# Earlier high and low splitting of the diff_out weight units, spread over the Pool and Vector streams around the differential-attention setup

A Trainium2 kernel in raw Bass, reviewed for correctness before it was run.

## The reference

~~~python
import jax, jax.numpy as jnp
from jax import lax
import numpy as np
D_MODEL = 1024
BATCH = 1
SEQ = 256
DEPTH = 2
N_A_LAYERS = DEPTH // 2
N_B_LAYERS = DEPTH - N_A_LAYERS
NSA_HEADS = 16
NSA_HEAD_DIM = D_MODEL // NSA_HEADS
NSA_KV_GROUPS = 2
NSA_HEADS_PER_GROUP = NSA_HEADS // NSA_KV_GROUPS
NSA_KV_WIDTH = NSA_KV_GROUPS * NSA_HEAD_DIM
NSA_GATE_WIDTH = 3 * NSA_HEADS
NSA_IN_WIDTH = D_MODEL + 6 * NSA_KV_WIDTH + NSA_GATE_WIDTH
CMP_BLOCK = 32
CMP_STRIDE = 16
CMP_MLP_HIDDEN = 128
SLC_BLOCK = 64
SLC_TOPK = 16
WINDOW = 512
NSA_Q_BLOCK = 64
FORCE_BONUS = 1000.0
DIFF_HEADS = 8
DIFF_HEAD_DIM = D_MODEL // (2 * DIFF_HEADS)
DIFF_V_DIM = 2 * DIFF_HEAD_DIM
DIFF_Q_BLOCK = 128
ROPE_THETA = 500000.0
ROPE_FRACTION = 4
D_FF = 2816
DEEPNORM_ALPHA = (2 * DEPTH) ** 0.25
DEEPNORM_BETA = (8 * DEPTH) ** -0.25
NORM_EPS = 1e-5
NEG = -1e30
kernel_name = 'yoco_nsa_diffattn_macaron_deepnorm'
def partial_rope(x, positions):
    d = x.shape[-1]
    r = d // ROPE_FRACTION
    half = r // 2
    inv = ROPE_THETA ** (-jnp.arange(half, dtype=jnp.float32) * 2.0 / r)
    ang = positions.astype(jnp.float32)[:, None] * inv[None, :]
    cos = jnp.cos(ang)[:, None, :].astype(x.dtype)
    sin = jnp.sin(ang)[:, None, :].astype(x.dtype)
    x1 = x[..., :half]
    x2 = x[..., half:r]
    return jnp.concatenate([x1 * cos - x2 * sin, x1 * sin + x2 * cos, x[..., r:]], axis=-1)
def layer_norm(x, g, b):
    xf = x.astype(jnp.float32)
    mu = jnp.mean(xf, axis=-1, keepdims=True)
    var = jnp.mean(jnp.square(xf - mu), axis=-1, keepdims=True)
    return ((xf - mu) * lax.rsqrt(var + NORM_EPS) * g + b).astype(x.dtype)
def rms_norm(x, g):
    xf = x.astype(jnp.float32)
    return (xf * lax.rsqrt(jnp.mean(jnp.square(xf), axis=-1, keepdims=True) + NORM_EPS) * g).astype(x.dtype)
def post_norm(x, f, g, b):
    return layer_norm(DEEPNORM_ALPHA * x + f, g, b)
def swiglu(x, w_gate, w_up, w_down):
    return (jax.nn.silu(x @ w_gate) * (x @ w_up)) @ w_down
def compress(k, pos_emb, w1, b1, w2):
    B, S, G, Dh = k.shape
    n_c = (S - CMP_BLOCK) // CMP_STRIDE + 1
    idx = np.arange(n_c)[:, None] * CMP_STRIDE + np.arange(CMP_BLOCK)[None, :]
    blocks = k[:, idx] + pos_emb[:, None, :]
    blocks = jnp.swapaxes(blocks, 2, 3).reshape(B, n_c, G, CMP_BLOCK * Dh)
    return jax.nn.gelu(blocks @ w1 + b1) @ w2
def cmp_to_slc_matrix(n_c, n_sel):
    c0 = np.arange(n_c)[:, None] * CMP_STRIDE
    s0 = np.arange(n_sel)[None, :] * SLC_BLOCK
    ov = np.minimum(c0 + CMP_BLOCK, s0 + SLC_BLOCK) - np.maximum(c0, s0)
    return (np.clip(ov, 0, None) / CMP_BLOCK).astype(np.float32)
def nsa_mixer(x, w_in, pos_k, w1_k, b1_k, w2_k, pos_v, w1_v, b1_v, w2_v, w_out, positions):
    B, S, _ = x.shape
    H, G, Hg, Dh = NSA_HEADS, NSA_KV_GROUPS, NSA_HEADS_PER_GROUP, NSA_HEAD_DIM
    QB = NSA_Q_BLOCK
    proj = x @ w_in
    cuts = [int(c) for c in np.cumsum([D_MODEL] + [NSA_KV_WIDTH] * 6)]
    q, kc, vc, ks, vs, kw, vw, gates = jnp.split(proj, cuts, axis=-1)
    q = q.reshape(B, S, H, Dh) * (Dh ** -0.5)
    q_rot = partial_rope(q, positions)
    kv = lambda t: t.reshape(B, S, G, Dh)
    k_cmp = compress(kv(kc), pos_k, w1_k, b1_k, w2_k)
    v_cmp = compress(kv(vc), pos_v, w1_v, b1_v, w2_v)
    n_c = k_cmp.shape[1]
    n_sel = S // SLC_BLOCK
    k_blocks = partial_rope(kv(ks), positions).reshape(B, n_sel, SLC_BLOCK, G, Dh).transpose(0, 3, 1, 2, 4)
    v_blocks = kv(vs).reshape(B, n_sel, SLC_BLOCK, G, Dh).transpose(0, 3, 1, 2, 4)
    pad = ((0, 0), (WINDOW, 0), (0, 0), (0, 0))
    kw_pad = jnp.pad(partial_rope(kv(kw), positions), pad)
    vw_pad = jnp.pad(kv(vw), pad)
    cmp_end = jnp.asarray(np.arange(n_c) * CMP_STRIDE + CMP_BLOCK - 1)
    overlap = jnp.asarray(cmp_to_slc_matrix(n_c, n_sel))
    k_top = min(SLC_TOPK, n_sel)
    nqb = S // QB
    bi = jnp.arange(B)[:, None, None, None]
    gi = jnp.arange(G)[None, None, :, None]
    blk = jnp.arange(n_sel)
    def to_blocks(t):
        return jnp.moveaxis(t.reshape(B, nqb, QB, G, Hg, Dh), 1, 0)
    def step(args):
        qc, qr, i = args
        t = i * QB + jnp.arange(QB)
        vis = cmp_end[None, :] <= t[:, None]
        s = jnp.einsum('bqghd,bcgd->bqghc', qc, k_cmp).astype(jnp.float32)
        s = jnp.where(vis[None, :, None, None, :], s, NEG)
        p_cmp = jax.nn.softmax(s, axis=-1) * jnp.any(vis, axis=-1)[None, :, None, None, None]
        o_cmp = jnp.einsum('bqghc,bcgd->bqghd', p_cmp.astype(v_cmp.dtype), v_cmp)
        cur = t // SLC_BLOCK
        imp = jnp.einsum('bqghc,cn->bqgn', p_cmp, overlap)
        forced = (blk[None] == 0) | (blk[None] == cur[:, None]) | (blk[None] == cur[:, None] - 1)
        valid = blk[None] <= cur[:, None]
        imp = jnp.where(valid[None, :, None, :], imp + jnp.where(forced, FORCE_BONUS, 0.0)[None, :, None, :], NEG)
        _, sel = lax.top_k(imp, k_top)
        k_sel = k_blocks[bi, gi, sel]
        v_sel = v_blocks[bi, gi, sel]
        key_pos = sel[..., None] * SLC_BLOCK + jnp.arange(SLC_BLOCK)
        ok = key_pos <= t[None, :, None, None, None]
        s = jnp.einsum('bqghd,bqgnkd->bqghnk', qr, k_sel).astype(jnp.float32)
        s = jnp.where(ok[:, :, :, None], s, NEG)
        p = jax.nn.softmax(s.reshape(s.shape[:4] + (-1,)), axis=-1).reshape(s.shape)
        o_slc = jnp.einsum('bqghnk,bqgnkd->bqghd', p.astype(v_sel.dtype), v_sel)
        start = i * QB
        k_win = lax.dynamic_slice_in_dim(kw_pad, start, QB + WINDOW, axis=1)
        v_win = lax.dynamic_slice_in_dim(vw_pad, start, QB + WINDOW, axis=1)
        kpos = start - WINDOW + jnp.arange(QB + WINDOW)
        okw = (kpos[None] <= t[:, None]) & (kpos[None] > t[:, None] - WINDOW) & (kpos[None] >= 0)
        s = jnp.einsum('bqghd,bkgd->bqghk', qr, k_win).astype(jnp.float32)
        s = jnp.where(okw[None, :, None, None, :], s, NEG)
        p = jax.nn.softmax(s, axis=-1)
        o_win = jnp.einsum('bqghk,bkgd->bqghd', p.astype(v_win.dtype), v_win)
        return o_cmp, o_slc, o_win
    outs = lax.map(step, (to_blocks(q), to_blocks(q_rot), jnp.arange(nqb)))
    o_cmp, o_slc, o_win = [jnp.moveaxis(o, 0, 1).reshape(B, S, H, Dh) for o in outs]
    g = jax.nn.sigmoid(gates.reshape(B, S, 3, H))[..., None]
    o = g[:, :, 0] * o_cmp + g[:, :, 1] * o_slc + g[:, :, 2] * o_win
    return o.reshape(B, S, D_MODEL) @ w_out
def shared_kv(x, w_kv, positions):
    B, S, _ = x.shape
    k, v = jnp.split(x @ w_kv, [D_MODEL], axis=-1)
    k = k.reshape(B, S, 2, DIFF_HEADS, DIFF_HEAD_DIM)
    k1 = partial_rope(k[:, :, 0], positions)
    k2 = partial_rope(k[:, :, 1], positions)
    return k1, k2, v.reshape(B, S, DIFF_HEADS, DIFF_V_DIM)
def diff_mixer(x, k1, k2, v, w_q, lq1, lk1, lq2, lk2, subln_g, w_out, positions, lambda_init):
    B, S, _ = x.shape
    H, Dh, QB = DIFF_HEADS, DIFF_HEAD_DIM, DIFF_Q_BLOCK
    q = (x @ w_q).reshape(B, S, 2, H, Dh) * (Dh ** -0.5)
    q1 = partial_rope(q[:, :, 0], positions)
    q2 = partial_rope(q[:, :, 1], positions)
    lam = (jnp.exp(jnp.sum(lq1.astype(jnp.float32) * lk1.astype(jnp.float32)))
           - jnp.exp(jnp.sum(lq2.astype(jnp.float32) * lk2.astype(jnp.float32))) + lambda_init)
    nqb = S // QB
    to_blocks = lambda t: jnp.moveaxis(t.reshape(B, nqb, QB, H, Dh), 1, 0)
    kpos = jnp.arange(S)
    def step(args):
        q1b, q2b, i = args
        t = i * QB + jnp.arange(QB)
        mask = (kpos[None, :] <= t[:, None])[None, None]
        def attn_map(qb, k):
            s = jnp.einsum('bqhd,bkhd->bhqk', qb, k).astype(jnp.float32)
            return jax.nn.softmax(jnp.where(mask, s, NEG), axis=-1)
        a = attn_map(q1b, k1) - lam * attn_map(q2b, k2)
        return jnp.einsum('bhqk,bkhe->bqhe', a.astype(v.dtype), v)
    o = lax.map(step, (to_blocks(q1), to_blocks(q2), jnp.arange(nqb)))
    o = jnp.moveaxis(o, 0, 1).reshape(B, S, H, DIFF_V_DIM)
    o = rms_norm(o, subln_g) * (1.0 - lambda_init)
    return o.reshape(B, S, D_MODEL) @ w_out
def setup_inputs(seed: int = 0) -> dict:
    key = jax.random.key(seed)
    ks = jax.random.split(key, 32)
    f32 = jnp.float32
    nrm = lambda k, shape, scale: jax.random.normal(k, shape, f32) * scale
    D, F, Dh = D_MODEL, D_FF, NSA_HEAD_DIM
    L_flat = CMP_BLOCK * Dh
    return {
        'x': nrm(ks[0], (BATCH, SEQ, D), 1.0),
        'ffn1_w_gate': nrm(ks[1], (DEPTH, D, F), D ** -0.5),
        'ffn1_w_up': nrm(ks[2], (DEPTH, D, F), D ** -0.5),
        'ffn1_w_down': nrm(ks[3], (DEPTH, F, D), F ** -0.5 * DEEPNORM_BETA),
        'ffn2_w_gate': nrm(ks[4], (DEPTH, D, F), D ** -0.5),
        'ffn2_w_up': nrm(ks[5], (DEPTH, D, F), D ** -0.5),
        'ffn2_w_down': nrm(ks[6], (DEPTH, F, D), F ** -0.5 * DEEPNORM_BETA),
        'ln_g': 1.0 + nrm(ks[7], (DEPTH, 3, D), 0.02),
        'ln_b': nrm(ks[8], (DEPTH, 3, D), 0.02),
        'a_w_in': nrm(ks[9], (N_A_LAYERS, D, NSA_IN_WIDTH), D ** -0.5),
        'a_cmp_pos_k': nrm(ks[10], (N_A_LAYERS, CMP_BLOCK, Dh), 0.02),
        'a_cmp_w1_k': nrm(ks[11], (N_A_LAYERS, L_flat, CMP_MLP_HIDDEN), L_flat ** -0.5),
        'a_cmp_b1_k': nrm(ks[12], (N_A_LAYERS, CMP_MLP_HIDDEN), 0.02),
        'a_cmp_w2_k': nrm(ks[13], (N_A_LAYERS, CMP_MLP_HIDDEN, Dh), CMP_MLP_HIDDEN ** -0.5),
        'a_cmp_pos_v': nrm(ks[14], (N_A_LAYERS, CMP_BLOCK, Dh), 0.02),
        'a_cmp_w1_v': nrm(ks[15], (N_A_LAYERS, L_flat, CMP_MLP_HIDDEN), L_flat ** -0.5),
        'a_cmp_b1_v': nrm(ks[16], (N_A_LAYERS, CMP_MLP_HIDDEN), 0.02),
        'a_cmp_w2_v': nrm(ks[17], (N_A_LAYERS, CMP_MLP_HIDDEN, Dh), CMP_MLP_HIDDEN ** -0.5),
        'a_w_out': nrm(ks[18], (N_A_LAYERS, D, D), D ** -0.5 * DEEPNORM_BETA),
        'b_w_kv_shared': nrm(ks[19], (D, 2 * D), D ** -0.5),
        'b_w_q': nrm(ks[20], (N_B_LAYERS, D, D), D ** -0.5),
        'b_lambda_q1': nrm(ks[21], (N_B_LAYERS, DIFF_HEAD_DIM), 0.1),
        'b_lambda_k1': nrm(ks[22], (N_B_LAYERS, DIFF_HEAD_DIM), 0.1),
        'b_lambda_q2': nrm(ks[23], (N_B_LAYERS, DIFF_HEAD_DIM), 0.1),
        'b_lambda_k2': nrm(ks[24], (N_B_LAYERS, DIFF_HEAD_DIM), 0.1),
        'b_subln_g': 1.0 + nrm(ks[25], (N_B_LAYERS, DIFF_V_DIM), 0.02),
        'b_w_out': nrm(ks[26], (N_B_LAYERS, D, D), D ** -0.5 * DEEPNORM_BETA),
    }
def reference(x, ffn1_w_gate, ffn1_w_up, ffn1_w_down, ffn2_w_gate, ffn2_w_up, ffn2_w_down,
              ln_g, ln_b, a_w_in, a_cmp_pos_k, a_cmp_w1_k, a_cmp_b1_k, a_cmp_w2_k,
              a_cmp_pos_v, a_cmp_w1_v, a_cmp_b1_v, a_cmp_w2_v, a_w_out,
              b_w_kv_shared, b_w_q, b_lambda_q1, b_lambda_k1, b_lambda_q2, b_lambda_k2,
              b_subln_g, b_w_out):
    S = x.shape[1]
    positions = jnp.arange(S)
    k1 = k2 = v = None
    for layer in range(DEPTH):
        x = post_norm(x, 0.5 * swiglu(x, ffn1_w_gate[layer], ffn1_w_up[layer], ffn1_w_down[layer]),
                      ln_g[layer, 0], ln_b[layer, 0])
        if layer < N_A_LAYERS:
            mix = nsa_mixer(x, a_w_in[layer], a_cmp_pos_k[layer], a_cmp_w1_k[layer], a_cmp_b1_k[layer],
                            a_cmp_w2_k[layer], a_cmp_pos_v[layer], a_cmp_w1_v[layer], a_cmp_b1_v[layer],
                            a_cmp_w2_v[layer], a_w_out[layer], positions)
        else:
            j = layer - N_A_LAYERS
            lambda_init = 0.8 - 0.6 * float(np.exp(-0.3 * layer))
            mix = diff_mixer(x, k1, k2, v, b_w_q[j], b_lambda_q1[j], b_lambda_k1[j], b_lambda_q2[j],
                             b_lambda_k2[j], b_subln_g[j], b_w_out[j], positions, lambda_init)
        x = post_norm(x, mix, ln_g[layer, 1], ln_b[layer, 1])
        x = post_norm(x, 0.5 * swiglu(x, ffn2_w_gate[layer], ffn2_w_up[layer], ffn2_w_down[layer]),
                      ln_g[layer, 2], ln_b[layer, 2])
        if layer == N_A_LAYERS - 1:
            k1, k2, v = shared_kv(x, b_w_kv_shared, positions)
    return x
_drawn_inputs = setup_inputs
def setup_inputs(seed=0):
    import zlib
    import numpy as np
    out = dict(_drawn_inputs(seed))
    spreads = {}
    factors = {'a_cmp_pos_k': 23.298,
     'a_cmp_w1_k': 2.775,
     'a_cmp_b1_k': 64.0,
     'a_cmp_w2_k': 2.895,
     'a_cmp_pos_v': 8.0,
     'a_cmp_b1_v': 8.0,
     'b_lambda_q1': 8.0,
     'b_lambda_k1': 8.0,
     'b_subln_g': 27.523}
    for name, (base, spread) in spreads.items():
        noise = np.random.default_rng([zlib.crc32(name.encode()), seed]).standard_normal(out[name].shape)
        drawn = base * np.exp(spread * noise) if base else spread * noise
        out[name] = __import__('jax').numpy.asarray(drawn.astype(out[name].dtype))
    for name, factor in factors.items():
        out[name] = (out[name] * factor).astype(out[name].dtype)
    return out
~~~

## The kernel before

This version passed the check below.

Parts that the change does not touch are left out, as marked.

~~~python
from contextlib import ExitStack
import concourse.bass as bass
from concourse import mybir
F32 = mybir.dt.float32
F32R = mybir.dt.float32r
BF16 = mybir.dt.bfloat16
ALU = mybir.AluOpType
ACT = mybir.ActivationFunctionType
AX = mybir.AxisListType
P = 128
SEQ, D, FF, DEPTH = 256, 1024, 2816, 2
TOKS = SEQ // P
KT = D // P
FT = FF // P
NSA_HEADS, NSA_GROUPS, DH = 16, 2, 64
CMP_BLOCK, CMP_STRIDE, HID = 32, 16, 128
N_CMP = (SEQ - CMP_BLOCK) // CMP_STRIDE + 1
SLC_BLOCK, SLC_TOPK, WINDOW = 64, 16, 512
DIFF_HEADS, DIFF_V = 8, 128
ROT = DH // 4
KV_COLS = 6 * NSA_GROUPS * DH + 3 * NSA_HEADS
ALPHA = (2 * DEPTH) ** 0.25
EPS = 1e-5
NEG = -1e30
LAMBDA_INIT = 0.8 - 0.6 * 0.7408182206817179
assert SEQ // SLC_BLOCK <= SLC_TOPK and SEQ <= WINDOW
assert TOKS == 2 and KT == 8
C_COS, C_SIN, C_CMP, C_ANY, C_HEAD, C_COLS = 0, 32, 64, 96, 98, 106
KC, VC, KS, VS, KW, VW, GT = 0, 128, 256, 384, 512, 640, 768
SLOTS = 4
UNIT = 2048
G_FULL = FF // 512
HALF = FF - 512 * G_FULL
UNITS_GU = 4 * G_FULL + 2
UNITS_DOWN = FT // 2
UNITS_FFN = UNITS_GU + UNITS_DOWN
DOWN_GROUPS = [[0, 1, 2], [3, 4, 5, 6], [7, 8, 9, 10]]
assert HALF == 256 and DOWN_GROUPS[-1][-1] == UNITS_DOWN - 1
STAGES = ["ffn0", "nsa_in", "nsa_out", "ffn1", "kv", "ffn2", "diff_q", "diff_out", "ffn3"]
STAGE_UNITS = {"nsa_in": 8, "nsa_out": 4, "kv": 8, "diff_q": 4, "diff_out": 4}
STAGE_UNITS.update({f"ffn{i}": UNITS_FFN for i in range(4)})
NORM_OF = {"ffn0": 0, "nsa_out": 1, "ffn1": 2, "ffn2": 3, "diff_out": 4, "ffn3": 5}
def attention_jobs(heads_per_turn):
    jobs, turns = [], []
    for tok in range(TOKS):
        for share in range(2):
            h0 = share * heads_per_turn
            per_job = 2 - tok
            sets = [list(range(h, h + per_job)) for h in range(h0, h0 + heads_per_turn, per_job)]
            jobs += [(len(turns), tok, heads, heads is sets[-1]) for heads in sets]
            turns.append((tok, share))
    return jobs, turns
NSA_JOBS, NSA_TURNS = attention_jobs(NSA_HEADS // 2)
DIFF_JOBS, DIFF_TURNS = attention_jobs(DIFF_HEADS // 2)
TILE0_DONE = {"nsa": (14, 15), "diff": (10, 11)}
LATE_PARTS = {"nsa": {6: (0,), 9: (1,), 11: (2,), 13: (3,)}, "diff": {2: (0,), 3: (2,), 4: (1,), 5: (3,)}}
def quarters(first, at_once):
    order = [(n, q) for n in range(4) for q in range(4)]
    return {first + i: order[i * at_once:(i + 1) * at_once] for i in range(16 // at_once)}
QUARTERS = {"nsa": quarters(8, 1), "diff": quarters(4, 2)}
def job_steps(jobs):
    for i in range(len(jobs) + 3):
        yield i, i < len(jobs), 0 <= i - 2 < len(jobs), i - 3
def ends_turn(jobs, j, turn):
    return j >= 0 and jobs[j][3] and jobs[j][0] == turn
def jobs_through(jobs, turn):
    return sum(job[0] <= turn for job in jobs)
def count_events():
    unit, fill, turn = {}, {}, []
    n = 0
    for stage in STAGES:
        unit[stage] = n
        n += STAGE_UNITS[stage]
    e = 1
    for stage in STAGES:
        groups = G_FULL + 2 if stage.startswith("ffn") else 2 if stage in ("nsa_in", "kv") else 1
        for g in range(groups):
            for tok in range(TOKS):
                fill[stage, g, tok] = e
                e += 1
    def pair(*name):
        turn.extend([(*name, 0), (*name, 1)])
    def four(*name):
        turn.extend([(*name, part) for part in range(4)])
    pair("x", "start", 0)
    pair("x", "start", 1)
    for stage in STAGES:
        if stage.startswith("ffn"):
            for g in range(G_FULL + 1):
                turn.extend([("h", stage, g, 0), ("h", stage, g, 1)])
        if stage == "nsa_in":
            turn.extend([("kc", 0), ("kc", 1)])
            pair("q", 0)
            turn.extend([("kr", 0), ("kr", 1), ("ks", 0), ("ks", 1)])
            four("qr", "nsa", 0)
            for i, _, tr, pv in job_steps(NSA_JOBS):
                if i == 0:
                    pair("q", 1)
                if tr:
                    turn.append(("p", "nsa", i - 2))
                if i == 3:
                    turn.append(("pc",))
                for part in LATE_PARTS["nsa"].get(i, ()):
                    turn.append(("qr", "nsa", 1, part))
                if i in TILE0_DONE["nsa"]:
                    turn.append(("x", "nsa_o", 0, TILE0_DONE["nsa"].index(i)))
            pair("x", "nsa_o", 1)
        if stage == "diff_q":
            for name in ("kr", "ks"):
                for tok in range(TOKS):
                    four(name, "diff", tok)
            four("qr", "diff", 0)
            for i, _, tr, pv in job_steps(DIFF_JOBS):
                if tr:
                    turn.append(("p", "diff", i - 2))
                for part in LATE_PARTS["diff"].get(i, ()):
                    turn.append(("qr", "diff", 1, part))
                if i in TILE0_DONE["diff"]:
                    turn.append(("x", "diff_o", 0, TILE0_DONE["diff"].index(i)))
            pair("x", "diff_o", 1)
        if stage in NORM_OF and stage != "ffn3":
            for tok in range(TOKS):
                pair("x", stage, tok)
    return unit, fill, {name: i for i, name in enumerate(turn)}, {
        name: i for i, name in enumerate([t for t in turn if t[0] in "xh"])}
UNIT_OF, FILL_OF, TURN_OF, SPLIT_OF = count_events()
def units_through(stage, g):
    if stage.startswith("ffn"):
        in_stage = min(4 * (g + 1), UNITS_GU) if g <= G_FULL else UNITS_FFN
    else:
        in_stage = 4 * (g + 1)
    return UNIT_OF[stage] + in_stage
TILE0_FILLS = {(s, g): e // TOKS + 1 for (s, g, tok), e in FILL_OF.items() if tok == 0}
N_UNITS = UNIT_OF["ffn3"] + UNITS_FFN
def unit_shape(n):
    stage = [s for s in STAGES if UNIT_OF[s] <= n][-1]
    j = n - UNIT_OF[stage]
    if stage.startswith("ffn"):
        return (4, 512) if j < 4 * G_FULL else (8, HALF) if j < UNITS_GU else (2, D)
    if stage in ("nsa_out", "diff_out"):
        return 2, D
    if stage == "nsa_in" and j in (2, 3):
        return 4, KV_COLS - 512
    return 4, 512
def build_program(nc, x_in, const, squares_in, w_gates, w_ups, w_downs, ln_g, ln_b, w_in, w_out_a,
                  cmp_pos, cmp_w1, cmp_b1, cmp_w2, w_kv, w_q, lambdas, subln_g, w_out_b, out):
    with ExitStack() as ctx:
        def sb(name, shape, dt=F32, scope=ctx):
            return scope.enter_context(nc.sbuf_tensor(name, shape, dt))
        def sem(name):
            return ctx.enter_context(nc.semaphore(name))
# ... lines 152 to 217 left out
        def flat(t):
            return t[:].rearrange("p a b -> p (a b)")
        beside = [v[:, a:a + 2 * DH * h].rearrange("p (h s d) -> p h s d", s=2, d=DH) for v, a, h in (
            (flat(nqs), 0, 4), (flat(nqs), 2048, 4), (flat(w1v).bitcast(F32R), 0, 16), (flat(xt_lo), 0, 16),
# ... lines 222 to 227 left out
        acc = ctx.enter_context(nc.psum_tensor("acc", [P, 4, 512], F32))
        trb = ctx.enter_context(nc.psum_tensor("trb", [P, 2, 512], F32))
        aux = ctx.enter_context(nc.psum_tensor("aux", [P, 2, 512], F32))
# ... lines 231 to 285 left out
        def weights(buf, n):
            k, c = unit_shape(n)
            return buf[:, n % SLOTS, 0:k * c].rearrange("p (k c) -> p k c", k=k)
        def rows(w, r0, k, c0, c):
            return w[r0:r0 + k * P, c0:c0 + c].rearrange("(k p) c -> p k c", p=P)
        def bc(ap, *shape):
            return ap.broadcast_to(list(shape))
        def filled(eng, stage, g, tok):
            if tok == 0:
# ... lines 295 to 299 left out
        def _(sp):
# ... lines 301 to 308 left out
            def load_ffn(stage):
                i = int(stage[3])
                n0 = UNIT_OF[stage]
                wg, wu, wd = w_gates[i], w_ups[i], w_downs[i]
                def group(g, peeled):
# ... lines 314 to 329 left out
            def load_columns(stage, w, chunks):
                n = UNIT_OF[stage]
                for c0, c in chunks:
                    for half in range(2):
                        load(n, rows(w, half * 512, 4, c0, c))
                        n += 1
            def load_rows(stage, w):
                for j in range(KT // 2):
                    load(UNIT_OF[stage] + j, rows(w, 2 * P * j, 2, 0, D))
            load_ffn("ffn0")
            load_columns("nsa_in", w_in, [(D, 512), (D + 512, KV_COLS - 512), (0, 512), (512, 512)])
# ... lines 341 to 344 left out
            load_columns("diff_q", w_q, [(0, 512), (512, 512)])
            load_rows("diff_out", w_out_b)
            load_ffn("ffn3")
            sp.wait_ge(x_ready, 2 * len(NORM_OF) - 1)
            sp.dma_start(out[0:P, :], x[:, 0, :]).then_inc(out_done, 16)
            for half in range(2):
# ... lines 351 to 355 left out
        def _(pool):
# ... lines 357 to 367 left out
            def load_norm(k):
                if k:
                    pool.wait_ge(x_ready, 2 * k)
                if k in (1, 4):
                    kind, jobs = ("nsa", NSA_JOBS) if k == 1 else ("diff", DIFF_JOBS)
                    pool.wait_ge(tr_full, TURN_OF["p", kind, len(jobs) - 1] + 1)
                for j, w in enumerate((ln_g, ln_b)):
                    pool.dma_start(norm_gb[:, j, :], w[k].partition_broadcast(P)).then_inc(norm_in, 16)
# ... lines 376 to 378 left out
                    link(pool.tensor_scalar(rstd[:, tok, 0:1], mean_var[:, tok, 1:2], EPS, None, ALU.add))
                    pool.tensor_tensor(rstd[:, tok, 1:2], rstd[:, tok, 0:1], half_pow[:, 0:1],
                                       ALU.pow).then_inc(rstd_ready, 1)
            def rotate(v, tok, heads):
                a, b = rope_a[:, 0:heads], rope_b[:, 0:heads]
                r, h = v[:, :, 0:ROT], ROT // 2
                link(pool.tensor_tensor(a, r, bc(cos2[:, tok:tok + 1, :], P, heads, ROT), ALU.mult))
                link(pool.tensor_tensor(b, r, bc(sin2[:, tok:tok + 1, :], P, heads, ROT), ALU.mult))
                link(pool.tensor_tensor(v[:, :, 0:h], a[:, :, 0:h], b[:, :, h:ROT], ALU.subtract))
                return pool.tensor_tensor(v[:, :, h:ROT], b[:, :, 0:h], a[:, :, h:ROT], ALU.add)
            def high_units(n0, n1):
                for n in range(n0, n1):
                    slot, (k, c) = n % SLOTS, unit_shape(n)
                    pool.wait_ge(raw_in[slot], 16 * (n // SLOTS + 1))
                    pool.wait_ge(unit_used, n - SLOTS + 1)
                    for q in range(4):
                        part = slice(q * k * c // 4, (q + 1) * k * c // 4)
                        ins = pool.tensor_copy(w_hi[:, slot, part], raw[:, slot, part])
                    ins.then_inc(hi_ready, 1)
            def heads_of(v, tok, c0, heads):
                return v[:, tok, c0:c0 + heads * DH].rearrange("p (h d) -> p h d", d=DH)
            link(pool.memset(half_pow[:], -0.5))
            load_norm(0)
            inverse_root(0)
            pool.wait_ge(const_in, 16)
            pool.wait_ge(x_ready, 2)
            pool.dma_start(w1k, cmp_w1[0].rearrange("(l p) h -> p l h", p=P)).then_inc(w1_in, 16)
            pool.dma_start(w1v[:], cmp_w1[1].rearrange("(l p) h -> p l h", p=P)).then_inc(w1_in, 16)
            for tok in range(TOKS):
                pool.wait_ge(acc_free, FILL_OF["nsa_in", 0, tok] + 1)
                for j, c in enumerate((KC, VC)):
                    dst = y[:, tok, j * 256:(j + 1) * 256].rearrange("p (g r d) -> p g r d", g=2, r=2)
                    for r in range(2):
                        ins = pool.tensor_copy(dst[:, :, r, :], heads_of(kv_a, tok, c, 2))
                ins.then_inc(k_dup, 1)
                link(rotate(heads_of(kv_a, tok, KS, 2), tok, 2))
                ins = rotate(heads_of(kv_a, tok, KW, 2), tok, 2)
                ins.then_inc(rope_done, 1)
                pool.wait_ge(rope_done, tok + 1)
            for tok in range(TOKS):
                pool.wait_ge(acc_free, FILL_OF["nsa_in", 1, tok] + 1)
                pool.wait_ge(tr_full, TURN_OF["q", tok, 1] + 1)
                if tok:
                    pool.wait_ge(rope_done, 3)
                rotate(heads_of(nq, tok, 0, 16), tok, 16).then_inc(rope_done, 1)
            high_units(UNIT_OF["nsa_out"], UNIT_OF["nsa_out"] + 4)
            load_norm(1)
            inverse_root(1)
            load_norm(2)
            inverse_root(2)
            for tok in range(TOKS):
                pool.wait_ge(acc_free, FILL_OF["kv", 0, tok] + 1)
                if tok:
                    pool.wait_ge(rope_done, 5)
                rotate(heads_of(k_nat, tok, 0, 16), tok, 16).then_inc(rope_done, 1)
            load_norm(3)
            inverse_root(3)
            for tok in range(TOKS):
                pool.wait_ge(acc_free, FILL_OF["diff_q", 0, tok] + 1)
                if tok:
                    pool.wait_ge(rope_done, 7)
                rotate(heads_of(dq, tok, 0, 16), tok, 16).then_inc(rope_done, 1)
            high_units(UNIT_OF["diff_out"], UNIT_OF["diff_out"] + 4)
            for k in range(len(DIFF_TURNS)):
                pool.wait_ge(rms_ready, k + 1)
                pool.tensor_tensor(rms[:, 1, k, :], rms[:, 0, k, :], half_pow[:], ALU.pow).then_inc(rms_pow, 1)
                if k == len(DIFF_TURNS) - 2:
                    load_norm(4)
            inverse_root(4)
            load_norm(5)
            inverse_root(5)
        @block.scalar
        def _(act):
            def split_unit(n, slot, in_count, used):
                act.wait_ge(raw_in[slot], in_count)
                if used is not None:
                    act.wait_ge(unit_used, used)
                k, c = unit_shape(n)
                act.activation(w_hi[:, slot, 0:k * c], raw[:, slot, 0:k * c], ACT.Copy).then_inc(hi_ready, 1)
            def split_units(n0, n1):
                for n in range(n0, min(n1, N_UNITS)):
                    split_unit(n, n % SLOTS, 16 * (n // SLOTS + 1), n - SLOTS + 1 if n >= SLOTS else None)
            def high_part(name, dst):
                act.wait_ge(tr_full, TURN_OF[name] + 1)
                act.activation(dst, trb[:, TURN_OF[name] % 2].rearrange("p (k c) -> p k c", c=P), ACT.Copy).then_inc(
                    tr_hi, 1)
            def copy_turned(name, dst):
                t = TURN_OF[name]
                act.wait_ge(tr_full, t + 1)
                act.activation(dst, trb[:, t % 2].rearrange("p (k c) -> p k c", c=P), ACT.Copy).then_inc(
                    tr_free[t % 2], 1)
            def copy_heads(name, tok, part, dst):
                copy_turned((*name, tok, part), dst[:, 4 * part:4 * part + 4, tok * P:(tok + 1) * P])
            def split_beside(k):
                act.wait_ge(rope_done, k + 1)
                dst, src = beside[k][:, :, 0, :], rotated[k]
                if len(src.shape) == 4:
                    for m in range(2):
                        ins = act.activation(dst[:, 2 * m:2 * m + 2], src[:, m], ACT.Copy)
                else:
                    ins = act.activation(dst, src, ACT.Copy)
                ins.then_inc(beside_hi, 1)
            def x_high(of, tok, parts=range(2)):
                for part in parts:
                    high_part(("x", of, tok, part), xt_hi[:, 4 * part:4 * part + 4, tok * P:(tok + 1) * P])
            def ffn_stage(stage, pending):
                n0, e0, t0 = UNIT_OF[stage], FILL_OF[stage, 0, 0], TURN_OF["h", stage, 0, 0]
                pending()
                def silu(tok, c):
                    act.activation(sil[:, tok, 0:c], acc[:, 2 * tok, 0:c], ACT.Silu).then_inc(silu_done, 1)
                def h_high(t, bank, g, tok, k):
                    act.wait_ge(tr_full, t + 1)
                    act.activation(ht_hi[:, bass.ds(4 * g, k), tok * P:(tok + 1) * P],
                                   trb[:, bank, 0:k * P].rearrange("p (k c) -> p k c", c=P),
                                   ACT.Copy).then_inc(tr_hi, 1)
                with act.Fori(0, G_FULL - 1) as g:
                    act.wait_ge(tile0_full, g + TILE0_FILLS[stage, 0])
                    silu(0, 512)
                    for j in range(4):
                        n = n0 + 4 + j
                        if j == 3:
                            act.wait_ge(unit_used, 4 * g + (n0 + 4))
                            silu(1, 512)
# ... lines 502 to 542 left out
            ffn_stage("ffn0", lambda: x_high("start", 1))
            n0 = UNIT_OF["nsa_in"]
            x_high("ffn0", 1)
            split_units(n0 + 4, n0 + 8)
# ... lines 547 to 581 left out
            x_high("nsa_o", 1)
            n0 = UNIT_OF["nsa_out"]
            split_units(n0 + 4, n0 + 6)
            x_high("nsa_out", 0)
            split_units(n0 + 6, n0 + 8)
            ffn_stage("ffn1", lambda: x_high("nsa_out", 1))
            n0 = UNIT_OF["kv"]
            x_high("ffn1", 1)
            split_units(n0 + 4, n0 + 12)
            ffn_stage("ffn2", lambda: None)
            n0 = UNIT_OF["diff_q"]
            x_high("ffn2", 1)
            for k in range(4, 6):
# ... lines 595 to 608 left out
            for i, sc, tr, pv in job_steps(DIFF_JOBS):
# ... lines 610 to 613 left out
                if sc:
                    exps("diff", DIFF_JOBS, i, len(NSA_JOBS))
                if i in TILE0_DONE["diff"]:
                    x_high("diff_o", 0, [TILE0_DONE["diff"].index(i)])
            x_high("diff_o", 1)
            n0 = UNIT_OF["diff_out"]
            split_units(n0 + 4, n0 + 6)
            x_high("diff_out", 0)
            split_units(n0 + 6, n0 + 8)
            ffn_stage("ffn3", lambda: x_high("diff_out", 1))
        @block.vector
        def _(dve):
# ... lines 626 to 635 left out
            def split_units(n0, n1):
                for n in range(n0, min(n1, N_UNITS)):
                    split_unit(n, n % SLOTS, n + 1)
            def low_quarter(n, q):
                slot, part = n % SLOTS, slice(q * 512, (q + 1) * 512)
                if q == 0:
# ... lines 642 to 655 left out
            def split_beside(k):
                dve.wait_ge(beside_hi, k + 1)
                hi, lo, src = beside[k][:, :, 0, :], beside[k][:, :, 1, :], rotated[k]
                if len(src.shape) == 4:
                    for m in range(2):
                        ins = dve.tensor_tensor(lo[:, 2 * m:2 * m + 2], src[:, m],
# ... lines 662 to 689 left out
            def ffn_stage(stage, pending):
                n0, e0, s0 = UNIT_OF[stage], FILL_OF[stage, 0, 0], SPLIT_OF["h", stage, 0, 0]
                t0 = TURN_OF["h", stage, 0, 0]
                i0 = 2 * (G_FULL + 1) * int(stage[3])
# ... lines 694 to 760 left out
            def out_stage(stage):
                n = UNIT_OF[stage] + 4
                norm(stage, 0)
                split_units(n, n + 2)
# ... lines 765 to 768 left out
            def maxima(jobs, i, base):
                _, tok, heads, _ = jobs[i]
                maps = 2 * len(heads)
                dve.wait_ge(score_full, base + i + 1)
                dve.tensor_reduce(neg_max[:, i % 3, 0:maps],
# ... lines 774 to 783 left out
            ffn_stage("ffn0", lambda: x_low("start", 1))
            n0 = UNIT_OF["nsa_in"]
            x_low("ffn0", 1)
            dve.wait_ge(small_in, 80)
# ... lines 788 to 878 left out
                dve.wait_ge(turn_read, turn + 1)
                link(dve.tensor_tensor(o, o, dst[1], ALU.add))
                dve.tensor_tensor(o, o, dst[2], ALU.add).then_inc(turn_mixed, 1)
            compressed_shift(0)
            for i, sc, tr, pv in job_steps(NSA_JOBS):
                if sc:
                    maxima(NSA_JOBS, i, 0)
                if i == 0:
                    copy_queries(1)
                if i == 1:
                    compressed_shift(1)
                if i == 3:
                    copy_turned(("pc",), pct[:])
                    split_beside(3)
                for n, q in QUARTERS["nsa"].get(i, ()):
                    low_quarter(UNIT_OF["nsa_out"] + n, q)
                if i in (4, 5):
                    compressed_share(i - 4)
                if pv >= 0 and NSA_JOBS[pv][3]:
                    nsa_mix(NSA_JOBS[pv][0])
                if i in TILE0_DONE["nsa"]:
                    x_low("nsa_o", 0, [TILE0_DONE["nsa"].index(i)])
            x_low("nsa_o", 1)
            out_stage("nsa_out")
            ffn_stage("ffn1", lambda: x_low("nsa_out", 1))
            n0 = UNIT_OF["kv"]
            x_low("ffn1", 1)
            for tok in range(TOKS):
                filled(dve, "kv", 0, tok)
                dve.tensor_copy(k_nat[:, tok, :], acc[:, 2 * tok:2 * tok + 2].rearrange("p a c -> p (a c)")).then_inc(
                    acc_free, 1)
                split_units(n0 + 4 + 2 * tok, n0 + 6 + 2 * tok)
            for tok in range(TOKS):
                filled(dve, "kv", 1, tok)
                dve.tensor_copy(v_b[:, tok, :], acc[:, 2 * tok:2 * tok + 2].rearrange("p a c -> p (a c)")).then_inc(
                    acc_free, 1)
                split_units(n0 + 8 + 2 * tok, n0 + 10 + 2 * tok)
            ffn_stage("ffn2", lambda: None)
            n0 = UNIT_OF["diff_q"]
            x_low("ffn2", 1)
            link(dve.tensor_tensor(lam_pr, lam_in[:, 0:4:2, :], lam_in[:, 1:4:2, :], ALU.mult))
            dve.tensor_reduce(lam[:, 0:2], lam_pr, AX.X, ALU.add).then_inc(lam_sum, 1)
            for k in range(4, 6):
                split_beside(k)
            def diff_queries_out(tok):
                filled(dve, "diff_q", 0, tok)
                dve.wait_ge(beside_ready, 5 + tok)
                dve.tensor_scalar(dq[:, tok, :], acc[:, 2 * tok:2 * tok + 2].rearrange("p a c -> p (a c)"),
                                  DH ** -0.5, None, ALU.mult).then_inc(acc_free, 1)
            diff_queries_out(0)
            dve.wait_ge(lam_exp, 1)
            link(dve.tensor_tensor(lam[:, 2:3], lam[:, 0:1], lam[:, 1:2], ALU.subtract))
            dve.tensor_scalar(lam[:, 3:4], lam[:, 2:3], LAMBDA_INIT, None, ALU.add)
            def copy_heads(name, tok, part, dst):
                copy_turned((name, "diff", tok, part), dst[:, 4 * part:4 * part + 4, tok * P:(tok + 1) * P])
            for part in (1, 3):
                copy_heads("kr", 0, part, dks[:, 0])
            split_beside(6)
            for part in (1, 3):
                copy_heads("kr", 1, part, dks[:, 0])
            for part in (1, 3):
                copy_heads("ks", 0, part, dks[:, 1])
            copy_heads("ks", 1, 1, dks[:, 1])
            diff_queries_out(1)
            copy_heads("ks", 1, 3, dks[:, 1])
            for part in (1, 3):
                copy_heads("qr", 0, part, dqs)
            split_beside(7)
            def diff_read(turn):
                tok, g = DIFF_TURNS[turn]
                heads = slice(4 * g, 4 * g + 4)
                dve.wait_ge(exp_done, len(NSA_JOBS) + jobs_through(DIFF_JOBS, turn))
                link(dve.reciprocal(share[:, :, 0:4], sums[:, tok, :, heads]))
                link(dve.tensor_scalar(share[:, 1, 0:4], share[:, 1, 0:4], lam[:, 3:4], None, ALU.mult))
                dve.wait_ge(turn_full, len(NSA_TURNS) + turn + 1)
                for m, dst in enumerate(diff_parts(turn)):
                    ins = dve.tensor_tensor(dst, acc[:, 2 + m].rearrange("p (h d) -> p h d", d=DIFF_V),
                                            bc(share[:, m, 0:4].unsqueeze(2), P, 4, DIFF_V), ALU.mult)
                ins.then_inc(turn_read, 1)
            def diff_parts(turn):
                tok, g = DIFF_TURNS[turn]
                return [v.rearrange("p (h d) -> p h d", d=DIFF_V)
                        for v in (dq[:, tok, g * 512:(g + 1) * 512], branch[0])]
            def diff_subtract(turn):
                o, t = diff_parts(turn)
                dve.wait_ge(turn_read, len(NSA_TURNS) + turn + 1)
                link(dve.tensor_tensor(o, o, t, ALU.subtract))
                link(dve.tensor_tensor(t, o, o, ALU.mult))
                link(dve.tensor_reduce(rms[:, 0, turn, :], t, AX.X, ALU.add))
                dve.tensor_scalar(rms[:, 0, turn, :], rms[:, 0, turn, :], 1.0 / DIFF_V, EPS, ALU.mult, ALU.add).then_inc(
                    rms_ready, 1)
            def diff_norm(turn):
                o, _ = diff_parts(turn)
                dve.wait_ge(rms_pow, turn + 1)
                link(dve.tensor_tensor(o, o, bc(rms[:, 1, turn, :].unsqueeze(2), P, 4, DIFF_V), ALU.mult))
                dve.scalar_tensor_tensor(o, o, 1.0 - LAMBDA_INIT, bc(sub_g[:].unsqueeze(1), P, 4, DIFF_V),
                                         ALU.mult, ALU.mult).then_inc(turn_mixed, 1)
            last = len(DIFF_TURNS) - 1
            norm_lag = (4, 3)
            for i, sc, tr, pv in job_steps(DIFF_JOBS):
                if sc:
                    maxima(DIFF_JOBS, i, len(NSA_JOBS))
                for n, q in QUARTERS["diff"].get(i, ()):
                    low_quarter(UNIT_OF["diff_out"] + n, q)
                for turn in range(last):
                    if ends_turn(DIFF_JOBS, pv - 1, turn):
                        diff_subtract(turn)
                    if turn < 2 and ends_turn(DIFF_JOBS, pv - norm_lag[turn], turn):
                        diff_norm(turn)
                if pv >= 0 and DIFF_JOBS[pv][3]:
                    diff_read(DIFF_JOBS[pv][0])
                if i in TILE0_DONE["diff"]:
                    x_low("diff_o", 0, [TILE0_DONE["diff"].index(i)])
            diff_subtract(last)
            diff_norm(last - 1)
            diff_norm(last)
            x_low("diff_o", 1)
            out_stage("diff_out")
            ffn_stage("ffn3", lambda: x_low("diff_out", 1))
        @block.tensor
        def _(pe):
            def three(out_ap, s_hi, s_lo, hi, lo, first, last):
                pe.matmul(out_ap, s_hi, hi, start=first, stop=False)
                pe.matmul(out_ap, s_hi, lo, start=False, stop=False)
                return pe.matmul(out_ap, s_lo, hi, start=False, stop=last)
            def columns_unit(n, j, tok, inner=None):
                hi, lo = weights(w_hi, n), weights(w_lo, n)
                cols = hi.shape[2]
                for k in range(4):
# ... lines 1008 to 1010 left out
                    ins = three(acc[:, 2 * tok + j // 2, 0:cols], xt_hi[:, kt, tok * P:(tok + 1) * P],
                                xt_lo[:, kt, tok * P:(tok + 1) * P], hi[:, k, :], lo[:, k, :], kt == 0, kt == KT - 1)
                return ins
            def half_unit(n, j, tok):
                hi, lo = weights(w_hi, n), weights(w_lo, n)
                for kt in range(KT):
                    ins = three(acc[:, 2 * tok + j, 0:HALF], xt_hi[:, kt, tok * P:(tok + 1) * P],
                                xt_lo[:, kt, tok * P:(tok + 1) * P], hi[:, kt, :], lo[:, kt, :], kt == 0,
                                kt == KT - 1)
                return ins
            def rows_unit(s_hi, s_lo, tiles):
                def emit(n, j, tok, halves=range(2)):
                    hi, lo = weights(w_hi, n), weights(w_lo, n)
                    for k in range(2):
                        kt = 2 * j + k
                        sh, sl = (s[:, kt, tok * P:(tok + 1) * P] for s in (s_hi, s_lo))
                        for c in halves:
                            cols = slice(c * 512, (c + 1) * 512)
                            ins = three(acc[:, 2 * tok + c], sh, sl, hi[:, k, cols], lo[:, k, cols], kt == 0,
                                        kt == tiles - 1)
                    return ins
                return emit
            def run_units(tok, n0, js, emit, ready=None, between=None, inner=None):
                for pos, j in enumerate(js):
# ... lines 1035 to 1040 left out
                    if tok == 1:
                        ins.then_inc(unit_used, 1)
                return ins
            def turn_blocks(t, bank, blocks, wait):
                if wait is not None:
# ... lines 1046 to 1073 left out
            def ffn_stage(stage, turn_rest, operand, next_x):
                n0, e0, t0 = UNIT_OF[stage], FILL_OF[stage, 0, 0], TURN_OF["h", stage, 0, 0]
                def turn_h(g, tok, k):
                    pe.wait_ge(acc_free, 2 * g + (e0 + tok + 1))
# ... lines 1078 to 1102 left out
                for i, js in enumerate(DOWN_GROUPS):
                    if i == len(DOWN_GROUPS) - 1:
                        for tok in range(TOKS):
                            copied("h", stage, G_FULL, tok)
                    ins = run_units(0, n0 + UNITS_GU, js, emit, between={
                        len(js) - 1: lambda: turn_h(G_FULL, 1, 2)}
                        if i == 0 else None)
                    if i == len(DOWN_GROUPS) - 1:
                        finish(0, ins)
                    if i == 0:
                        open_acc(e + 1)
                    if stage == "ffn3" and i == len(DOWN_GROUPS) - 1:
                        for half in range(2):
                            for j in js:
# ... lines 1117 to 1122 left out
                    ins = run_units(1, n0 + UNITS_GU, js, emit, between={
                        3: lambda: turn_x(stage, 0)} if next_x and i == len(DOWN_GROUPS) - 1 else None)
                    if i == len(DOWN_GROUPS) - 1:
                        finish(1, ins)
            def out_stage(stage, o_name):
                n0, e = UNIT_OF[stage], FILL_OF[stage, 0, 0]
                emit = rows_unit(xt_hi, xt_lo, KT)
                turns = len(NSA_TURNS) if stage == "nsa_out" else len(NSA_TURNS) + len(DIFF_TURNS)
                jobs = len(NSA_JOBS) if stage == "nsa_out" else len(NSA_JOBS) + len(DIFF_JOBS)
                src = nq if stage == "nsa_out" else dq
                def turn_o():
# ... lines 1134 to 1153 left out
            def turn_p(kind, i, base):
                pe.wait_ge(exp_done, base + i + 1)
                turn(("p", kind, i), [probs[:, i % 3, j * P:(j + 1) * P] for j in range(4)])
            def values(kind, jobs, j, v_of, width, first, per_turn):
                turn_no, tok, heads, last = jobs[j]
                if j == 0 or jobs[j - 1][3]:
                    first(turn_no)
                copied("p", kind, j)
                k = 0
# ... lines 1163 to 1182 left out
            ffn_stage("ffn0", turn_start, ("x", "start"), True)
            n0 = UNIT_OF["nsa_in"]
            def turn_kc(b):
                pe.wait_ge(k_dup, 2)
# ... lines 1187 to 1286 left out
            ffn_stage("ffn1", lambda: turn_x("nsa_out", 1), ("x", "nsa_out"), True)
            n0, e = UNIT_OF["kv"], FILL_OF["kv", 0, 0]
            group(0, e, n0, range(4), columns_unit, {3: lambda: turn_x("ffn1", 1)}, ("x", "ffn1", 0))
            group(1, e + 1, n0, range(4), columns_unit, None, ("x", "ffn1", 1))
            group(0, e + 2, n0 + 4, range(4), columns_unit)
            group(1, e + 3, n0 + 4, range(4), columns_unit)
            ffn_stage("ffn2", lambda: None, ("x", "ffn1"), True)
            n0, e = UNIT_OF["diff_q"], FILL_OF["diff_q", 0, 0]
            def swap_keys(parts):
                for tok, part in parts:
# ... lines 1297 to 1307 left out
            pe.wait_ge(acc_free, e + 1)
            base = len(NSA_JOBS)
            def diff_first(turn_no):
                if turn_no:
                    pe.wait_ge(turn_read, len(NSA_TURNS) + turn_no)
            for i, sc, tr, pv in job_steps(DIFF_JOBS):
                if i in (0, 2):
# ... lines 1315 to 1332 left out
                if i in TILE0_DONE["diff"]:
                    half = TILE0_DONE["diff"].index(i)
                    pe.wait_ge(turn_mixed, len(NSA_TURNS) + half + 1)
                    turn_wide(("x", "diff_o", 0), dq[:, 0, :], [half])
            out_stage("diff_out", "diff_o")
            ffn_stage("ffn3", lambda: turn_x("diff_out", 1), ("x", "diff_out"), False)
def constants():
    import numpy as np
# ... lines 1341 to 1346 left out
    for tok in range(TOKS):
        a = np.tile(ang[tok * P:(tok + 1) * P], (1, 2))
# ... lines 1349 to 1354 left out
    c[:, C_HEAD:C_HEAD + 8] = (q[:, None] // 16) == np.arange(8)[None, :]
    return c, squares
def kernel(**inputs):
    import numpy as np
# ... lines 1359 to 1362 left out
    def dram(name, a):
        a = np.ascontiguousarray(a)
        arrays[name] = a
        return nc.dram_tensor(name, a.shape, mybir.dt.from_np(a.dtype), kind="ExternalInput").ap()
    a = {k: np.asarray(v) for k, v in inputs.items()}
    def ffn(which):
        return [dram(f"ffn{b}_{which}_{layer}", a[f"ffn{b}_{which}"][layer]) for layer in range(DEPTH) for b in (1, 2)]
    def two(name):
        return [a[f"a_cmp_{name}_k"][0], a[f"a_cmp_{name}_v"][0]]
    args = [
        dram("x_in", a["x"][0]),
# ... lines 1374 to 1389 left out
        nc.dram_tensor("out", (SEQ, D), F32, kind="ExternalOutput").ap(),
    ]
    build_program(nc, *args)
    r = run(nc, [arrays], core_ids=[0])
    return r.results[0]["out"].reshape(1, SEQ, D)
~~~

## The change

The four `diff_out` weight units must be split into a high part (Pool) and a low part (Vector) before the output projection. The change starts that work sooner. Pool splits the first two units before rotating the second query tile. Vector fits unit 0's quarters between the key copies, units 1 and 2 into job steps 0 to 3, and unit 3 into steps 5 to 8. This should take Vector work out of the later attention steps and free the raw slots earlier.

~~~diff
--- before.py
+++ after.py
@@ -53,12 +53,12 @@
 NSA_JOBS, NSA_TURNS = attention_jobs(NSA_HEADS // 2)
 DIFF_JOBS, DIFF_TURNS = attention_jobs(DIFF_HEADS // 2)
 TILE0_DONE = {"nsa": (14, 15), "diff": (10, 11)}
 LATE_PARTS = {"nsa": {6: (0,), 9: (1,), 11: (2,), 13: (3,)}, "diff": {2: (0,), 3: (2,), 4: (1,), 5: (3,)}}
-def quarters(first, at_once):
-    order = [(n, q) for n in range(4) for q in range(4)]
-    return {first + i: order[i * at_once:(i + 1) * at_once] for i in range(16 // at_once)}
-QUARTERS = {"nsa": quarters(8, 1), "diff": quarters(4, 2)}
+def quarters(first, units, at_once):
+    order = [(n, q) for n in units for q in range(4)]
+    return {first + i: order[i * at_once:(i + 1) * at_once] for i in range(len(order) // at_once)}
+QUARTERS = {"nsa": quarters(8, range(4), 1), "diff": {**quarters(0, (1, 2), 2), **quarters(5, (3,), 1)}}
 def job_steps(jobs):
     for i in range(len(jobs) + 3):
         yield i, i < len(jobs), 0 <= i - 2 < len(jobs), i - 3
 def ends_turn(jobs, j, turn):
@@ -435,11 +435,12 @@
             inverse_root(3)
             for tok in range(TOKS):
                 pool.wait_ge(acc_free, FILL_OF["diff_q", 0, tok] + 1)
                 if tok:
+                    high_units(UNIT_OF["diff_out"], UNIT_OF["diff_out"] + 2)
                     pool.wait_ge(rope_done, 7)
                 rotate(heads_of(dq, tok, 0, 16), tok, 16).then_inc(rope_done, 1)
-            high_units(UNIT_OF["diff_out"], UNIT_OF["diff_out"] + 4)
+            high_units(UNIT_OF["diff_out"] + 2, UNIT_OF["diff_out"] + 4)
             for k in range(len(DIFF_TURNS)):
                 pool.wait_ge(rms_ready, k + 1)
                 pool.tensor_tensor(rms[:, 1, k, :], rms[:, 0, k, :], half_pow[:], ALU.pow).then_inc(rms_pow, 1)
                 if k == len(DIFF_TURNS) - 2:
@@ -935,10 +936,12 @@
                 copy_heads("kr", 0, part, dks[:, 0])
             split_beside(6)
             for part in (1, 3):
                 copy_heads("kr", 1, part, dks[:, 0])
+                low_quarter(UNIT_OF["diff_out"], part // 2)
             for part in (1, 3):
                 copy_heads("ks", 0, part, dks[:, 1])
+                low_quarter(UNIT_OF["diff_out"], 2 + part // 2)
             copy_heads("ks", 1, 1, dks[:, 1])
             diff_queries_out(1)
             copy_heads("ks", 1, 3, dks[:, 1])
             for part in (1, 3):
~~~

## The check

The check is the build for the chip, then a run in the instruction-level simulator with its race detector on. The run must end, and the outputs must be finite and agree with the reference within bounds. The ways it can end:

A. it passes
B. a data race: two accesses to the same memory (SBUF, PSUM or DRAM) that nothing orders, a PSUM bank conflict among them
C. a semaphore race: a wait that different increments can meet, or an increment or clear that is not ordered with a wait and can change what the wait sees
D. deadlock or hang: instructions wait on each other for ever, whether the build finds the cycle, the simulator stops, or the run times out
E. NaN or inf turns up in an output or on the way
F. wrong values: finite, but they differ from the reference by more than the check allows
G. a read of memory that was never written or still holds another tile's data, or an access out of bounds
H. the build refuses the kernel: no space, an operand or instruction that the hardware rules do not allow, or a check of the builder such as low-precision accumulation
I. the chip stops the program with an error

## The review, before the run

**Tables and coverage.** `DIFF_JOBS` has 4 jobs for tile 0 and 8 for tile 1, so `job_steps` runs i = 0..14.
- `quarters(0, (1, 2), 2)` gives keys 0..3, and `quarters(5, (3,), 1)` gives keys 5..8. The keys do not collide and all are visited.
- Unit 0 gets quarters `part // 2` = 0, 1 and then `2 + part // 2` = 2, 3.
- Each of the 16 quarters is issued once, in ascending order. A unit is (2, 1024) = 2048 columns, so four slices of 512 cover it.
- `quarters(8, range(4), 1)` reproduces the old NSA table.

**Pool counts.** The unit numbers are `diff_q` 119..122 and `diff_out` 123..126. Pool still splits 123, 124, 125, 126 in order, once each, so the `hi_ready` totals do not change. For unit 123 the waits are `raw_in[3]` >= 496 and `unit_used` >= 120. Both depend only on `diff_q` units being consumed, which is done by the time the second query tile is in PSUM. `rope_done` still reaches 7 and then 8. Slot reuse in `w_hi` keeps its `unit_used` guard.

**Order between Pool and Vector.** This place deserves the least trust. Each engine executes its own stream in order, so both new positions must be traced together.

Pool, with tok = 1:
1. `pool.wait_ge(acc_free, FILL_OF["diff_q", 0, tok] + 1)`. Counting fills from 1, `diff_q` holds 53 and 54, so this waits for 55.
2. The new `high_units(UNIT_OF["diff_out"], UNIT_OF["diff_out"] + 2)`, whose first `then_inc(hi_ready, 1)` brings `hi_ready` to 124.

Vector, after `split_beside(6)`:
1. `copy_heads("kr", 1, 1, ...)`, then the new `low_quarter(123, 0)`.
2. Quarters 1, 2 and 3, with the other key copies between them.
3. `copy_heads("ks", 1, 1, ...)`.
4. `diff_queries_out(1)`, which issues the increment that takes `acc_free` to 55.

`low_quarter` forms the low part from `raw` and `w_hi`, so it needs `w_hi` of unit 123. Its `if q == 0:` branch is where it waits. The body is not shown, but `split_unit(n, n % SLOTS, n + 1)` fixes the convention: `hi_ready` >= n + 1 = 124. Only Pool's `high_units` splits unit 123. `hi_ready` therefore stands at 123 until Pool passes its `acc_free` wait.

The cycle is then closed:
- Vector at `low_quarter(123, 0)` waits for Pool's `hi_ready` 124.
- Pool waits for `acc_free` 55.
- `acc_free` 55 comes from Vector's `diff_queries_out(1)`, later in the same Vector stream.

**Can something else release it?**
- The `acc_free` wait cannot be met early. It is what orders Pool's rotation of `dq[:, 1]` after Vector's write, and the previous version passed a race check resting on it.
- `rope_done` 7 comes from Pool's own tok = 0 rotation, so it does not help.
- ACT's next visible high splits are `n0 + 4` onward, after the diff jobs, and those jobs need the keys that Vector has not copied.
- PE cannot help either, because tile 1's evacuation belongs to Vector.

In the old version the quarters began at job step 4, long after `diff_queries_out(1)`, so no cycle existed.

**If the hidden wait were absent.** Vector would read `w_hi` slot 3 while Pool had yet to write it. That is unlikely, since the old placement also needed a wait.

**Other points found safe.** Units 1 to 3 are split after `diff_queries_out(1)`, so their placement would be sound. `low_quarter` touches no PSUM. Shapes, dtypes and numerics are unchanged. No new allocation or operand form appears, so the build rules are not at stake.

Chances: A 4%, B 2%, C 1%, D 91%, E 0.5%, F 0.5%, G 0.5%, H 0.3%, I 0.2%.

Forecast: D.

## The result

The version deadlocked.

~~~text
DeadlockException: Deadlock detected!
simulate(): machine quiescent with 34 timeline(s) still parked — deadlock:
  core 0 I-1329: parked on SemWait { wait: SyncWait { sync_type: semaphore, id: 119, ant_name: Some("tr_full"), wait_mode: sem_ge_imm, wait_value: Some(114), wait_reg: None }, receive_overhead_ns: 8 }
  core 0 I-1331: parked on DeviceAcquire { device: Engine { engine: Activation, component: WAIT_STAGE }, role: OTHER, parts: DeviceParts { mask: 65535, mode: 0 } }
  core 0 I-1333: parked on DeviceAcquire { device: Engine { engine: Activation, component: WAIT_STAGE }, role: OTHER, parts: DeviceParts { mask: 65535, mode: 0 } }
  core 0 I-1335: parked on DeviceAcquire { device: Engine { engine: Activation, component: WAIT_STAGE }, role: OTHER, parts: DeviceParts { mask: 65535, mode: 0 } }
  core 0 I-1337: parked on DeviceAcquire { device: Engine { engine: Activation, component: WAIT_STAGE }, role: OTHER, parts: DeviceParts { mask: 65535, mode: 0 } }
  core 0 I-1339: parked on DeviceAcquire { device: Engine { engine: Activation, component: WAIT_STAGE }, role: OTHER, parts: DeviceParts { mask: 65535, mode: 0 } }
  core 0 I-1341: parked on DeviceAcquire { device: Engine { engine: Activation, component: WAIT_STAGE }, role: OTHER, parts: DeviceParts { mask: 65535, mode: 0 } }
  core 0 I-1342: parked on DeviceAcquire { device: Engine { engine: Activation, component: WAIT_STAGE }, role: OTHER, parts: DeviceParts { mask: 65535, mode: 0 } }
  core 0 I-1343: parked on DeviceAcquire { device: Engine { engine: Activation, component: WAIT_STAGE }, role: OTHER, parts: DeviceParts { mask: 65535, mode: 0 } }
  core 0 I-1344: parked on DeviceAcquire { device: Engine { engine: Activation, component: ISSUE_QUEUE }, role: OTHER, parts: DeviceParts { mask: 65535, mode: 0 } }
  core 0 I-1344: parked on DeviceAcquire { device: Engine { engine: Activation, component: SEQ }, role: OTHER, parts: DeviceParts { mask: 65535, mode: 0 } }
  core 0 I-2344: parked on SemWait { wait: SyncWait { sync_type: semaphore, id: 111, ant_name: Some("hi_ready"), wait_mode: sem_ge_imm, wait_value: Some(124), wait_reg: None }, receive_overhead_ns: 7 }
  core 0 I-2346: parked on DeviceAcquire { device: Engine { engine: DVE, component: WAIT_STAGE }, role: OTHER, parts: DeviceParts { mask: 65535, mode: 0 } }
  core 0 I-2347: parked on DeviceAcquire { device: Engine { engine: DVE, component: WAIT_STAGE }, role: OTHER, parts: DeviceParts { mask: 65535, mode: 0 } }
[cut]
~~~

## The repair

A later version passed the same check. Against the failing version:

~~~diff
--- before.py
+++ after.py
@@ -428,21 +428,22 @@
             inverse_root(2)
             for tok in range(TOKS):
                 pool.wait_ge(acc_free, FILL_OF["kv", 0, tok] + 1)
                 if tok:
                     pool.wait_ge(rope_done, 5)
                 rotate(heads_of(k_nat, tok, 0, 16), tok, 16).then_inc(rope_done, 1)
             load_norm(3)
             inverse_root(3)
             for tok in range(TOKS):
+                if tok:
+                    high_units(UNIT_OF["diff_out"], UNIT_OF["diff_out"] + 2)
                 pool.wait_ge(acc_free, FILL_OF["diff_q", 0, tok] + 1)
                 if tok:
-                    high_units(UNIT_OF["diff_out"], UNIT_OF["diff_out"] + 2)
                     pool.wait_ge(rope_done, 7)
                 rotate(heads_of(dq, tok, 0, 16), tok, 16).then_inc(rope_done, 1)
             high_units(UNIT_OF["diff_out"] + 2, UNIT_OF["diff_out"] + 4)
             for k in range(len(DIFF_TURNS)):
                 pool.wait_ge(rms_ready, k + 1)
                 pool.tensor_tensor(rms[:, 1, k, :], rms[:, 0, k, :], half_pow[:], ALU.pow).then_inc(rms_pow, 1)
                 if k == len(DIFF_TURNS) - 2:
                     load_norm(4)
             inverse_root(4)
~~~

## Why

**The fault.** The Vector edit forms a cycle, and the Pool edit does not take the split out of it. By the code, the Vector edit alone would also deadlock, since the split's old place was behind the same `acc_free` wait (not run). On Pool, `high_units(UNIT_OF["diff_out"], UNIT_OF["diff_out"] + 2)` was placed after `pool.wait_ge(acc_free, FILL_OF["diff_q", 0, tok] + 1)` in the tok = 1 trip. On Vector, `low_quarter(UNIT_OF["diff_out"], part // 2)` was placed before `diff_queries_out(1)`.

**Numbers.** An FFN stage has 33 units, so `diff_q` is 119 to 122 and `diff_out` starts at 123. `FILL_OF["diff_q", 0, 1]` is 54, so Pool's wait asks for `acc_free` >= 55.

**Code order.**
- Pool: tok 0 rotation, the `acc_free` >= 55 wait, the split of unit 123 (which brings `hi_ready` to 124), then the `rope_done` wait and the tok 1 rotation.
- Vector: `split_beside(6)`, the copy of `kr` tile 1 part 1, quarter 0 of unit 123, later the `ks` copies except tile 1 part 3, then `diff_queries_out(1)` with its `acc_free` increment.

Vector at quarter 0 waits for a split that Pool issues only after its `acc_free` wait. Pool waits for an increment that Vector issues only after quarter 0. Neither can move.

**The message.** The DVE entry is a wait on `hi_ready` with value 124, which is 123 + 1. The body of `low_quarter` is left out, but this entry shows that it waits. Of the Vector splits printed above, only the quarters of unit 123 could ask for that value.

The Activation entry follows from the same stop. Counted through `count_events`, `kr` tile 1 takes turns 107 to 110 and `ks` tile 0 takes 111 to 114. Vector's parts 1 and 3 are even turns, so they use bank 0 of `trb`. Vector stopped after turn 108, so turn 110 is never copied out and turn 112 cannot reuse bank 0. Turn 113 then never happens, and a copy of it waits for `tr_full` 114. The two-bank wait on the tensor engine and ACT's copies of the even parts are in omitted lines, so this step is inferred, but the value fits exactly.

**The repair.** It moves the two-unit `high_units` call, under its own `if tok:`, above the `acc_free` wait. By the printed lines, the split then needs three things:
- the tok 0 rotation, fed by `diff_queries_out(0)`, which precedes the key copies;
- `raw_in[3]` >= 496 for unit 123 and `raw_in[0]` >= 512 for unit 124;
- `unit_used` >= 120 and >= 121.

For unit 123, the one that quarter 0 waits for, none of these can depend on Vector work after quarter 0, since the later version ran to the end; the tensor engine's lines that raise `unit_used` here are omitted. The edge from Pool's split back to `diff_queries_out(1)` is gone, so this is a cure. The rotation keeps both its `acc_free` wait and its `rope_done` wait, so its ordering is unchanged.

The repair leaves the `quarters` table, the later split of units 2 and 3, and Vector's new quarters as they were. The later version passed with them, so they are not at fault once the split stands above the `acc_free` wait.

**Not settled.** Pool's own entry is in the cut part of the message, so its stop at `acc_free` 55 is derived from the code. Moving Vector's quarters after `diff_queries_out(1)` instead should also break the cycle; not run.

## On a chip

The chip would hang too, because the cycle is made of semaphore waits in two in-order streams and does not depend on the checker. This rests on the code and on the Trainium skill's "Debugging Trainium Hangs", which lists an unsatisfiable set of semaphore waits as a cause of hangs; no chip run is shown.

## The review in hindsight

The review was right. The deciding step was to write out both streams in order and count the two values: "Vector at `low_quarter(123, 0)` waits for Pool's `hi_ready` 124" against "`acc_free` 55 comes from Vector's `diff_queries_out(1)`, later in the same Vector stream". It then asked whether anything else could release either wait, and ruled out `rope_done`, ACT and PE.

The main hidden link was the wait inside `low_quarter`. The review took it from the convention `split_unit(n, n % SLOTS, n + 1)` and said what would follow if it were absent. The tool's `hi_ready` value 124 confirmed it. No real flaw shows in the part that decided the case.

## What to carry to other kernels

When a consumer is moved earlier in its stream, whether or not its producer moves too, list for the producer every wait that precedes it in its own stream. Follow each of those waits to the increment that meets it, and check that the increment does not come after the moved consumer in the consumer's stream. Here the split itself needed neither `acc_free` nor the rotation; once the quarters had moved, standing behind a wait whose increment came after them was enough to deadlock, and moving it above that wait was enough to pass.
